# A change to a kernel

A Trainium2 kernel in raw Bass. Each change is traced through the code before it is run; then its result is given, and at the end why.

## The inputs

From the reference program:

~~~python
D_MODEL = 1024
BATCH = 1
SEQ = 512
DEPTH = 1
N_MIXERS = 4
N_SSD_LAYERS = (DEPTH + N_MIXERS - 1) // N_MIXERS
N_GLA_LAYERS = (DEPTH + N_MIXERS - 2) // N_MIXERS
N_RWKV_LAYERS = (DEPTH + N_MIXERS - 3) // N_MIXERS
N_S5_LAYERS = (DEPTH + N_MIXERS - 4) // N_MIXERS
DEEPNORM_ALPHA = (2 * DEPTH) ** 0.25
DEEPNORM_BETA = (8 * DEPTH) ** -0.25
LN_EPS = 1e-5
RMS_EPS = 1e-5
SSD_D_INNER = 2 * D_MODEL
SSD_HEAD_DIM = 64
SSD_N_HEADS = SSD_D_INNER // SSD_HEAD_DIM
SSD_N_GROUPS = 4
SSD_D_STATE = 128
SSD_CONV = 4
SSD_CHUNK = 64
SSD_CONV_DIM = SSD_D_INNER + 2 * SSD_N_GROUPS * SSD_D_STATE
SSD_IN_DIM = SSD_D_INNER + SSD_CONV_DIM + SSD_N_HEADS
GLA_N_HEADS = 4
GLA_D_K = D_MODEL // 2
GLA_D_V = D_MODEL
GLA_GATE_RANK = 16
GLA_TAU = 16.0
GLA_CHUNK = 64
GLA_IN_DIM = 2 * GLA_D_K + 2 * GLA_D_V + GLA_GATE_RANK
RWKV_HEAD_DIM = 64
RWKV_N_HEADS = D_MODEL // RWKV_HEAD_DIM
RWKV_DECAY_LORA = 64
RWKV_A_LORA = 64
RWKV_GATE_LORA = 160
RWKV_GN_EPS = 64e-5
TOP_K = 2
~~~

The reference program's inputs, by name, type and shape:

~~~text
x: float32 [1, 512, 1024]
c: float32 [1, 1024]
ada_w: float32 [1, 1024, 6144]
ada_b: float32 [1, 6144]
ln1_g: float32 [1, 1024]
ln1_b: float32 [1, 1024]
ln2_g: float32 [1, 1024]
ln2_b: float32 [1, 1024]
ssd_w_in: float32 [1, 1024, 5152]
ssd_conv_w: float32 [1, 4, 3072]
ssd_conv_b: float32 [1, 3072]
ssd_dt_bias: float32 [1, 32]
ssd_a_log: float32 [1, 32]
ssd_d: float32 [1, 32]
ssd_norm_g: float32 [1, 2048]
ssd_w_out: float32 [1, 2048, 1024]
gla_w_in: float32 [0, 1024, 3088]
gla_w_gate: float32 [0, 16, 512]
gla_b_gate: float32 [0, 512]
gla_norm_g: float32 [0, 1024]
gla_w_out: float32 [0, 1024, 1024]
rwkv_mu: float32 [0, 6, 1024]
rwkv_w_in: float32 [0, 3, 1024, 1024]
rwkv_w0: float32 [0, 1024]
rwkv_w_w1: float32 [0, 1024, 64]
rwkv_w_w2: float32 [0, 64, 1024]
rwkv_a0: float32 [0, 1024]
rwkv_w_a1: float32 [0, 1024, 64]
rwkv_w_a2: float32 [0, 64, 1024]
rwkv_w_g1: float32 [0, 1024, 160]
rwkv_w_g2: float32 [0, 160, 1024]
rwkv_k_k: float32 [0, 1024]
rwkv_k_a: float32 [0, 1024]
rwkv_r_k: float32 [0, 16, 64]
rwkv_gn_g: float32 [0, 1024]
rwkv_gn_b: float32 [0, 1024]
rwkv_w_out: float32 [0, 1024, 1024]
s5_w_in: float32 [0, 1024, 1024]
s5_a_re: float32 [0, 64, 64]
s5_a_im: float32 [0, 64, 64]
s5_log_dt: float32 [0, 64]
s5_b_re: float32 [0, 64, 64, 16]
s5_b_im: float32 [0, 64, 64, 16]
s5_c_re: float32 [0, 64, 16, 64]
s5_c_im: float32 [0, 64, 16, 64]
s5_d: float32 [0, 1024]
s5_w_glu: float32 [0, 1024, 2048]
s5_w_out: float32 [0, 1024, 1024]
moe_w_up: float32 [1, 16, 1024, 2048]
moe_w_down: float32 [1, 16, 1024, 1024]
router_w: float32 [1024, 16]
router_b: float32 [16]
~~~

## The kernel

This version passes the check below. Parts that the changes do not touch are left out, as marked.

~~~python
from contextlib import ExitStack
import numpy as np
import concourse.bass as bass
from concourse import mybir
F32 = mybir.dt.float32
F32R = mybir.dt.float32r
I32 = mybir.dt.int32
ALU = mybir.AluOpType
ACT = mybir.ActivationFunctionType
AX = mybir.AxisListType
ds = bass.ds
P = 128
D = 1024
T = 512
DC = D // P
# ... lines 16 to 23 left out
XBC = 2
# ... lines 25 to 30 left out
ALPHA = 2.0 ** 0.25
EPS = 1e-5
MU = DC + DC // 2
CONSTS = 16
# ... lines 35 to 43 stand in the diff
          d_skip, norm_g, w_out, w_up, w_down, router_w, router_b, out):
    ctx = ExitStack()
    with ctx:
        def space(stack, name, words, dtype):
            whole = stack.enter_context(nc.sbuf_tensor(name, [P, words], dtype))
            top = [0]
            def place(n, at=None):
                if at is None:
                    at = top[0]
                    top[0] += n
                assert at + n <= words, (name, at + n)
                return whole[:, at:at + n]
# ... lines 56 to 59 left out
        place = space(ctx, "both", 10174 + TT, F32)
        ident = place(P)
        ones = place(P)
        causal = place(P)
        before = place(P)
# ... lines 65 to 68 left out
        modc = place(2 * DC)
        rowa, rowb = modc[:, 0:DC], modc[:, DC:]
# ... lines 71 to 73 left out
        cact = place(DC)
# ... lines 75 to 83 left out
        oacc = place(TT * D).rearrange("p (t n) -> p t n", t=TT)
# ... lines 85 to 90 left out
        modr = place(4 * D).rearrange("p (g n) -> p g n", g=4)
        both = place
        nblk_i = ctx.enter_context(nc.sbuf_tensor("nblk_i", [1, 2], I32))
        h2d = nc.dram_tensor("h2d", (T, D), F32).ap()
        ydram = nc.dram_tensor("ydram", (ROWS, D), F32).ap()
        half = ExitStack()
        space(half, "below", 21000, F32)
        place = space(half, "raw", 2 * DC * D, F32)
        raw = place(2 * DC * D).rearrange("p (i n) -> p i n", i=DC)
        half.close()
        half = ExitStack()
        place = space(half, "ssd_r", 2 * DC * T + 4 * D + 2 * 4 * T + G * T + HG, F32R)
        hin = place(2 * DC * T).rearrange("p (s k t) -> p s k t", s=2, k=DC)
        wsplit = place(4 * D).rearrange("p (u s n) -> p u s n", u=2, s=2)
# ... lines 105 to 107 left out
        wopen = [wsplit[:, 0], wsplit[:, 1], ysplit[:, :, 2:4, :].rearrange("p s k t -> p s (k t)"),
                 acg.rearrange("p (s g) t -> p s (g t)", s=2)]
        place = space(half, "ssd", 23724, F32)
        stage = place(2 * D).rearrange("p (u n) -> p u n", u=2)
        adaA_at = place.top[0]
        xT = place(4 * T).rearrange("p (k t) -> p k t", k=4)
        bT = place(T)
        cT = place(T)
        conv = place(2 * T).rearrange("p (s t) -> p s t", s=2)
        yT = place(4 * T).rearrange("p (k t) -> p k t", k=4)
# ... lines 118 to 124 stand in the diff
        m_at = place.top[0]
        mh = place(4 * T).rearrange("p (h c t) -> p h c t", h=4, c=TT)
        ch = place(4 * 3 * P).rearrange("p (h t) -> p h t", h=4)
# ... lines 128 to 135 left out
        acc = place(D)
        ada = place(2 * D).rearrange("p (s n) -> p s n", s=2)
        hraw = ada.rearrange("p s (h t) -> p (s h) t", h=2)
        pieces = [ada[:, 0, :], ada[:, 1, :], conv.rearrange("p s t -> p (s t)"), ch.rearrange("p h t -> p (h t)")[:, 0:D],
                  ebc.rearrange("p s t -> p (s t)"), place(D, state_at)]
        diag = [place(D, state_at + D).rearrange("p (k n) -> p k n", k=DC),
# ... lines 142 to 146 left out
        wlate = [hin[:, 0, 0:4, :].rearrange("p k t -> p (k t)").rearrange("p (s n) -> p s n", s=2),
# ... lines 148 to 151 left out
        accA = place(2 * D, state_at)
        wdt = place(DC * 32, m_at).rearrange("p (k n) -> p k n", k=DC)
        dtsplit = [ysplit[:, part, 0, 0:DC * 32].rearrange("p (k n) -> p k n", k=DC) for part in range(2)]
# ... lines 155 to 161 left out
        place = space(half, "moe", 21000, F32)
        hid = place(D)
        sgate = place(D)
# ... lines 165 to 167 left out
        xt = place(TT * D).rearrange("p (t n) -> p t n", t=TT)
        lnr = place(2 * D).rearrange("p (a n) -> p a n", a=2)
        ring = [place(2 * D, at) for at in (ring_at + 10 * D, ring_at + 12 * D, ring_at, ring_at + 2 * D, ring_at + 6 * D, ring_at + 8 * D)]
        place.top[0] = ring_at + 14 * D
        lnr2 = ring[0].rearrange("p (a n) -> p a n", a=2)
        x1 = oacc
        h2f = [oacc[:, t, :] for t in range(TT)]
        xg = place(D)
        yblk = place(D)
        first = [lnr[:, 0, :], lnr[:, 1, :], ring[4][:, 0:D], ring[5][:, 0:D]]
        second = [xg, hid, ring[4][:, D:], ring[5][:, D:]]
# ... lines 179 to 197 left out
        place = space(half, "moe_r", 21200, F32R)
        wr = place(PARTS * 4 * D).rearrange("p (u s n) -> p u s n", u=PARTS, s=2)
# ... lines 200 to 205 left out
        place = space(half, "moe_i", 2 * (BLOCKS + 2) + 2, I32)
# ... lines 207 to 210 left out
        ps = ctx.enter_context(nc.psum_tensor("ps", [P, 8, 512], F32))
        bank = lambda i: ps[:, i, :]
# ... lines 213 to 215 left out
        ld_c, ld_small, ld_x, ld_wdt, ld_b0, ld_bg, ld_ln, ld_r, ld_out = sems("ld_c ld_small ld_x ld_wdt ld_b0 ld_bg ld_ln ld_r ld_out")
        s_const, s_cols, s_acc0, s_adaA, s_modp, s_rowp, s_rowc = sems("s_const s_cols s_acc0 s_adaA s_modp s_rowp s_rowc")
        s_xtp, s_hraw, s_hinh, s_hinl, s_hinv = sems("s_xtp s_hraw s_hinh s_hinl s_hinv")
# ... lines 219 to 236 left out
        ld_adaA = [sem(f"ld_adaA{i}") for i in range(DC)]
        ld_ada = [sem(f"ld_ada{i}") for i in range(2)]
        ld_u = [sem(f"ld_u{i}") for i in range(2)]
# ... lines 240 to 248 stand in the diff
        turn_bank = lambda h: 6 + h % 2
        x_banks = (0, 6, 7, 1)
        row_bank = (2, 4, 6, 0)
# ... lines 252 to 269 left out
        def moe_loads(b, i):
            return 16 * (MU // RING) * b + 16 * (i // RING)
        @block.sync
        def _(sp):
# ... lines 274 to 305 stand in the diff
            def ada_piece(g, k):
                sp.wait_ge(s_adau, DC * g + max(k, 1))
                sp.dma_start(ada[:, k % 2, :], adaA_v[:, k, ds(g * D + 2 * D, D)]).then_inc(ld_ada[k % 2], 16)
            def mod_piece(k):
# ... lines 310 to 315 left out
                sp.dma_start(pieces[k], adaA_v[:, k, ds((G - 1) * D + 2 * D, D)]).then_inc(ld_adaA[k], 16)
            def last_turn():
# ... lines 318 to 327 left out
                sp.dma_start(acc[0:1, :], ada_b[0:1, ds(g * D + 2 * D, D)]).then_inc(ld_bg, 16)
# ... lines 329 to 339 left out
                for t in range(TT):
                    sp.dma_start(xt[:, t, :], x[0, t * P:(t + 1) * P, :]).then_inc(ld_x, 16)
                load_o(2)
                load_o(3)
                for i, row in enumerate((ln1_g, ln1_b)):
                    sp.dma_start(lnr[:, i, :], row[0:1, :].broadcast_to([P, D])).then_inc(ld_ln, 16)
                for k in range(3, DC - 2):
                    mod_piece(k)
            def turn(g):
# ... lines 349 to 352 left out
                sp.dma_start(acc[0:1, :], ada_b[0:1, ds(g * D + 2 * D, D)]).then_inc(ld_bg, 16)
# ... lines 354 to 375 left out
            def load_up(e, i):
                sp.dma_start(ring[i % RING], up_v[ds(e, 1), :, i, :].rearrange("a p n -> p (a n)")).then_inc(ld_w[i % RING], 16)
            def load_down(e, j, last=False):
                i = (0 if last else DC) + j
                sp.dma_start(ring[i % RING].rearrange("p (k n) -> p k n", k=2),
# ... lines 381 to 388 stand in the diff
                load_raw(i)
            sp.wait_ge(s_wo, TT)
            load_up(1, 4)
            load_up(1, 5)
# ... lines 393 to 402 left out
            for t in range(TT):
                sp.wait_ge(s_h2f, t + 1)
                sp.dma_start(h2d[t * P:(t + 1) * P, :], oacc[:, t, :]).then_inc(ld_h2, 16)
# ... lines 406 to 410 left out
            def load_rest(b, up_e, dn_e):
                for i in range(DC if isinstance(b, int) else RING, MU):
                    if isinstance(b, int) and i == DC:
                        sp.wait_ge(s_x1p, 2 * TT)
                    sp.wait_ge(s_wl, moe_unit(b, i) - RING + 1)
# ... lines 416 to 419 left out
            def load_next(b, up_n):
                for i in range(RING):
                    sp.wait_ge(s_wl, moe_unit(b, MU + i) - RING + 1)
# ... lines 423 to 429 left out
            for j in range(4):
                sp.wait_ge(s_wl, moe_unit(final, MU + j) - RING + 1)
# ... lines 432 to 434 left out
            for t in range(TT):
# ... lines 436 to 439 left out
                sp.dma_start(first[t], ydram[t * P:(t + 1) * P, :]).then_inc(ld_y[t], 16)
                sp.dma_start(second[t], ydram[T + t * P:T + (t + 1) * P, :]).then_inc(ld_y[t], 16)
                if t == 2:
                    sp.wait_ge(s_wl, moe_unit(final, MU + 1))
                    for i, row in enumerate((ln2_g, ln2_b)):
                        sp.dma_start(lnr2[:, i, :], row[0:1, :].broadcast_to([P, D])).then_inc(ld_ln, 16)
# ... lines 446 to 453 left out
        def _(pool):
            pool.memset(ones, 1.0).then_inc(s_const, 1)
# ... lines 456 to 461 left out
            sel_of = lambda out, op, base, pattern, cm: pool.affine_select(out=out, in_=ones[:, 0:out.free_size()], compare_op=op, fill=0.0, base=base, pattern=pattern, channel_multiplier=cm)
# ... lines 463 to 478 left out
            def unit_low(u, slot, to=None):
                to = wsplit[:, slot] if to is None else to
                pool.wait_ge(s_uh, u + 1)
                pool.tensor_tensor(to[:, 1, :], stage[:, slot, :], to[:, 0, :].bitcast(F32), ALU.subtract).then_inc(s_ul, 1)
            def hin_low(k):
# ... lines 484 to 497 stand in the diff
            pool.wait_ge(s_ul, NT)
            pool.wait_ge(s_unit, OPEN)
            pool.memset(acg[64:128].bitcast(F32), 0.0).then_inc(s_dtpool, 1)
# ... lines 501 to 505 left out
            pool.wait_ge(s_xtp, DC)
            pool.memset(oacc, 0.0).then_inc(s_const, 1)
            pool.wait_ge(s_const, CONSTS + 1)
            for a in range(2):
                pool.dma_start(ydram.rearrange("(a t p) n -> p a t n", a=2, p=P)[:, a], oacc).then_inc(ld_zero, 16)
# ... lines 511 to 515 left out
            def turn(g, last):
                heads_after = {1: (0, 1), 2: (2,), 3: (3,), 4: (4, 5), 5: (6, 7)}
                for i in range(TU - (XU if last else 0)):
                    unit_low(TU * g + (XU + i), i % 2, wlate[i - 6] if last and i >= 6 else None)
# ... lines 520 to 533 left out
            def gather(n):
# ... lines 535 to 538 left out
                pool.sem_inc(s_ready, 1)
                pool.indirect_dma_start(xg, None, h2d, bass.IndirectOffsetOnAxis(ap=gix, axis=0),
                                        bounds_check=T - 1, oob_is_err=False).then_inc(ld_g, 16)
            def select(n):
# ... lines 543 to 545 left out
                pool.sem_inc(s_ready, 1)
# ... lines 547 to 549 left out
            def scatter(n, rows):
# ... lines 551 to 554 left out
                pool.sem_inc(s_ready, 1)
# ... lines 556 to 586 left out
            pool.sem_inc(s_ready, 1)
# ... lines 588 to 591 left out
            pool.sem_inc(s_first, 1)
            pool.wait_ge(s_wl, moe_unit(final + 1, 0) + 1)
            pool.sem_inc(s_ready, 1)
            for t in range(TT):
                pool.wait_ge(ld_y[t], 48 if t == 0 else 32)
# ... lines 597 to 603 left out
        def _(act):
            act.sem_inc(s_e, 1)
# ... lines 606 to 615 left out
            act.activation(cact, ccol, ACT.Silu).then_inc(s_cols, 1)
            def unit_high(u, slot, nth):
                act.wait_ge(ld_u[slot], 16 * nth)
                if isinstance(u, int) and u < XU:
                    if u >= OPEN:
                        act.wait_ge(s_unit, u - OPEN + 1)
                    to = wopen[u % OPEN]
                else:
# ... lines 624 to 653 stand in the diff
            act.activation(dtv[1][0:32], dtv[1][0:32], ACT.Exp, scale=-1.0).then_inc(s_prea, 1)
            unit_high(4, 0, 3)
            act.wait_ge(s_pre, 2)
# ... lines 657 to 659 left out
            act.activation(dtv[2][0:32], dtv[4][0:32], ACT.Exp, scale=-1.0).then_inc(s_prea, 1)
            def turn_unit(g, i):
                unit_high(TU * g + (XU + i), i % 2, TU // 2 * g + (XU // 2 + i // 2 + 1))
            def conv0(g, i):
# ... lines 664 to 668 left out
                act.activation(conv[:, i % 2, :], bank(open_bank(i) if isinstance(g, int) and g == 0 else i % 2), ACT.Identity, bias=gtaps[:, 4, i:i + 1],
                               scale=gtaps[:, 3, i:i + 1]).then_inc(s_cv0, 1)
            def silu(g, i):
                act.wait_ge(s_cv, NT * g + i + 1)
                to = bT if i == 0 else cT if i == 1 else xT[:, i - XBC, :]
                act.activation(to, conv[:, i % 2, :], ACT.Silu).then_inc(s_silu, 1)
            def zcopy(g, i):
                act.wait_ge(s_unit, unit_z(g, i) + 1)
                act.activation(yT[:, i, :], bank(i % 2), ACT.Identity).then_inc(s_zc, 1)
# ... lines 678 to 688 left out
            def turn(g, last):
                turn_unit(g, 1)
                act.wait_ge(s_btr, g + 1)
                act.activation(btok, bank4(5), ACT.Identity).then_inc(s_btok, 1)
# ... lines 693 to 724 left out
                for q in range(4):
                    act.activation(ysplit[:, 0, q, :], yT[:, q, :], ACT.Identity, scale=gnd[:, 0, q:q + 1]).then_inc(s_yh, 1)
# ... lines 727 to 734 left out
                if last:
                    act.wait_ge(s_abc, HG * G)
                    for i in (6, 7):
                        act.wait_ge(ld_u[i % 2], 16 * (TU // 2 * g + (XU // 2 + i // 2 + 1)))
                        act.activation(wlate[i - 6][:, 0, :], stage[:, i % 2, :], ACT.Identity).then_inc(s_uh, 1)
# ... lines 740 to 753 left out
            act.activation(ysplit[0:32, 0, 1, :], stk[0:32], ACT.Identity).then_inc(s_prea, 1)
# ... lines 755 to 770 left out
            def half_rows(h):
# ... lines 772 to 774 left out
                act.activation(preT[h % 4], bank4(turn_bank(h)), ACT.Identity).then_inc(s_h2tc, 1)
            def deviation(t):
                act.wait_ge(s_var1, t + 1)
                act.activation(rstd[:, t:t + 1], mv[:, t, 1:2], ACT.Sqrt, bias=epsc).then_inc(s_sd1, 1)
# ... lines 779 to 786 left out
            def fold_copy(i):
                act.wait_ge(s_rws, 2 + i)
                n = i % 2
                act.activation(modr[:, 2 - i // 2, n * 512:(n + 1) * 512], bank(fold_bank[i]), ACT.Identity).then_inc(s_fold, 1)
            def normalise(t):
                act.wait_ge(s_shift, t + 1)
                act.wait_ge(s_h2t, TT + t + 1)
                act.activation(xt[:, t, :], xt[:, t, :], ACT.Identity, bias=shift[:, t:t + 1], scale=rstd[:, t:t + 1]).then_inc(s_nrm, 1)
            def high(b, i):
                act.wait_ge(ld_w[i % RING], moe_loads(b, i))
# ... lines 797 to 800 left out
                act.activation(wr[:, part_slot(i), 0, :], ring[i % RING], ACT.Identity).then_inc(s_wh, 1)
            act.sem_inc(s_wh, AHEAD + DC + 4)
            act.sem_inc(s_hTh, 2)
            act.sem_inc(s_xeh, 2)
# ... lines 805 to 818 left out
            def rows_high(n, j):
                act.wait_ge(s_xgt, 2 * n + j + 1)
                act.activation(xe[:, 0, 4 * j:4 * j + 4, :], bank4(4 + j), ACT.Identity).then_inc(s_xeh, 1)
            def hidden_high(n, j, to):
                act.wait_ge(s_hp, 2 * n + j + 3)
                act.activation(to[:, 0, 4 * j:4 * j + 4, :], bank4(4 + j), ACT.Identity).then_inc(s_hTh, 1)
# ... lines 825 to 831 left out
            def moe_first():
# ... lines 833 to 835 left out
                act.activation(extra, bank4(4), ACT.Identity).then_inc(s_xeh, 1)
# ... lines 837 to 865 left out
            for k in range(4):
                op = act.activation(xfull[:, k, :], ps[:, 4, k * P:(k + 1) * P], ACT.Identity, bias=rowb[:, k:k + 1], scale=rowa[:, k:k + 1])
            op.then_inc(s_xfa, 1)
            act.wait_ge(s_fold, 4)
            act.activation(lnr, lnr, ACT.Identity, scale=ALPHA).then_inc(s_fold, 1)
# ... lines 871 to 880 left out
            act.activation(rows2[:, 0, :], yblk, ACT.Identity).then_inc(s_lasth, 1)
            for t in range(TT):
                act.wait_ge(s_var1, TT + t + 1)
                act.activation(rstd[:, t:t + 1], mv[:, t, 1:2], ACT.Sqrt, bias=epsc).then_inc(s_sd1, 1)
                if t < TT - 1:
                    act.wait_ge(s_shift, TT + t + 1)
                    act.activation(first[t], first[t], ACT.Identity, scale=rstd[:, t:t + 1]).then_inc(s_nrm, 1)
        @block.vector
        def _(dve):
            for s in (s_oacc, s_var, s_stu, s_adau, s_yl, s_bcu, s_ye):
                dve.sem_inc(s, 1)
            dve.memset(accA, 0.0).then_inc(s_acc0, 1)
            dve.wait_ge(s_acc0, 1)
            dve.memset(accA[32:33, D:2 * D], 1.0).then_inc(s_acc0, 1)
            dve.memset(acc, 0.0).then_inc(s_accz, 1)
            dve.wait_ge(s_const, CONSTS)
            dve.tensor_copy(gmask[32:64, :], gmask[0:32, :]).then_inc(s_rowc, 1)
            dve.tensor_reduce(every8, ident.rearrange("p (a j) -> p j a", j=HG), AX.X, ALU.add).then_inc(s_rowc, 1)
            dve.wait_ge(s_rowc, 2)
# ... lines 900 to 927 stand in the diff
                dve.tensor_copy(gtaps[:, :, 2:NT], taps[:, :, ds(4 * g, 4)]).then_inc(s_gtap, 1)
                dve.wait_ge(s_gtap, 3 * g + 3)
            def xbc_tile(g, i):
                dve.wait_ge(s_cv0, NT * g + i + 1)
                for n, k in enumerate((2, 1, 0)):
# ... lines 933 to 935 left out
                    op = dve.scalar_tensor_tensor(conv[:, i % 2, s:], ps[:, open_bank(i) if isinstance(g, int) and g == 0 else i % 2, 0:T - s], gtaps[:, k, i:i + 1],
# ... lines 937 to 953 left out
            def ada_piece(g, k):
# ... lines 955 to 959 left out
                dve.scalar_tensor_tensor(acc, ada[:, k % 2, :], cact[:, k:k + 1], acc, ALU.mult, ALU.add).then_inc(s_adau, 1)
# ... lines 961 to 990 left out
            def centre_weights():
                dve.wait_ge(s_rws, 1)
                link(dve.tensor_reduce(sums2, ps[:, 5, 0:2 * DC * E].rearrange("p (a k e) -> p a e k", a=2, k=DC), AX.X, ALU.add))
                dve.scalar_tensor_tensor(rwc, sums2[:, 0, :].unsqueeze(1).broadcast_to([P, DC, E]), -1.0 / D, rwpb[:, 0], ALU.mult, ALU.add).then_inc(s_rwc, 1)
            def residual(n, t):
                cols = slice(n * 512, (n + 1) * 512)
                i = n * TT + t
                o, to = oacc[:, t, cols], xt[:, t, cols]
# ... lines 999 to 1002 left out
                dve.scalar_tensor_tensor(to, to, ALPHA, o, ALU.mult, ALU.add).then_inc(s_prex, 1)
# ... lines 1004 to 1018 left out
            def turn(g, last):
# ... lines 1020 to 1077 left out
                if last:
                    router_weights()
                    dve.wait_ge(ld_x, 16 + 16 * TT)
# ... lines 1081 to 1138 left out
            def scale(t):
# ... lines 1140 to 1147 left out
            def low(b, i):
                dve.wait_ge(s_wh, moe_unit(b, i) + 1)
                dve.tensor_tensor(wr[:, part_slot(i), 1, :], ring[i % RING], wr[:, part_slot(i), 0, :].bitcast(F32), ALU.subtract).then_inc(s_wl, 1)
            dve.sem_inc(s_wl, AHEAD + DC + 4)
            dve.sem_inc(s_hid, 2)
            dve.sem_inc(s_xel, 3)
# ... lines 1154 to 1244 left out
            def hidden_low(n, j, to):
                dve.wait_ge(s_hTh, 2 * n + j + 3)
                h = slice(4 * j, 4 * j + 4)
                dve.tensor_tensor(to[:, 1, h, :], bank4(4 + j), to[:, 0, h, :].bitcast(F32), ALU.subtract).then_inc(s_hTl, 1)
# ... lines 1249 to 1300 left out
            for r in range(1, ROUNDS):
                these = slice(r * E, (r + 1) * E)
# ... lines 1303 to 1325 left out
            def finish(t):
# ... lines 1327 to 1331 left out
                if t == TT - 1:
                    dve.wait_ge(s_shift, 2 * TT)
                    for n in range(2):
                        cols = slice(n * 512, (n + 1) * 512)
# ... lines 1336 to 1343 left out
        def _(pe):
            mm = nc.tensor.matmul
            pe.wait_ge(s_const, CONSTS)
# ... lines 1347 to 1353 stand in the diff
            def small_rows():
                pe.wait_ge(ld_small, 16 * 8)
# ... lines 1356 to 1371 stand in the diff
            def tile(u, slot, to):
                pe.wait_ge(s_ul, u + 1)
                wh, wl = parts(slot, DC, P)
                for k in range(DC):
                    mm(to, wh[:, k, :], hin[:, 0, k, :], start=(k == 0), stop=False)
                    mm(to, wh[:, k, :], hin[:, 1, k, :], start=False, stop=False)
                    op = mm(to, wl[:, k, :], hin[:, 0, k, :], start=False, stop=(k == DC - 1))
                op.then_inc(s_unit, 1)
            def xbc_tile(g, i):
                if isinstance(g, int) and g == 0:
                    pe.wait_ge(s_hraw, DC - 1 + i % 2)
# ... lines 1383 to 1386 left out
                tile(unit_x(g, i), i % 2, bank(open_bank(i) if isinstance(g, int) and g == 0 else i % 2))
            def z_tile(g, i):
                if i >= 2:
                    pe.wait_ge(s_zc, ZT * g + i - 1)
                elif i == 0:
                    pe.wait_ge(s_xw, 3 * g + 1)
# ... lines 1393 to 1448 stand in the diff
            pe.wait_ge(s_rowc, 6)
            acl = acg.rearrange("p g (c t) -> p (g c) t", t=P)
            for j in range(HG):
                op = mm(ps[:, 2, j * 16:(j + 1) * 16], every8r[:, j:j + 1].broadcast_to([P, P]), acl[:, :, P - 1], start=True, stop=True)
# ... lines 1453 to 1457 left out
            def acum_rows(g, h):
# ... lines 1459 to 1462 left out
                mm(bank(2 + h % 2), every8r[:, h:h + 1].broadcast_to([P, P]),
                   acg[:, ds(g, 1), :].rearrange("p a t -> p (a t)"), start=True, stop=True).then_inc(s_abc, 1)
            def state_sum(g, k):
# ... lines 1466 to 1470 left out
                mm(bank(5), btok[:, k, :], xw[:, k, :], start=True, stop=True).then_inc(s_st, 1)
            def y_pair(g, q):
# ... lines 1473 to 1479 left out
                for k in range(TT):
                    for hh in range(2):
                        h = 2 * q + hh
                        o = ps[hh * HD:(hh + 1) * HD, 6 + q % 2, k * P:(k + 1) * P]
                        op = mm(o, xdt[:, k, h * HD:(h + 1) * HD], mh[:, h % 4, k, :], start=True, stop=(k == 0))
                        if k:
# ... lines 1486 to 1492 stand in the diff
            def project(n, t):
                i = n * TT + t
                if i == 0:
# ... lines 1496 to 1500 left out
                for kk in range(2):
# ... lines 1502 to 1504 left out
                    for k2 in range(2):
                        k = 2 * kk + k2
                        wh, wl = (part[:, s, k2 * 512:(k2 + 1) * 512] for s in range(2))
                        yh, yl = (ysplit[:, s, k, t * P:(t + 1) * P] for s in range(2))
                        mm(bank(wo_bank(i)), yh, wh, start=(k == 0), stop=False)
                        mm(bank(wo_bank(i)), yh, wl, start=False, stop=False)
                        op = mm(bank(wo_bank(i)), yl, wh, start=False, stop=(k == 3))
# ... lines 1512 to 1520 left out
            def half_logits(h):
# ... lines 1522 to 1525 left out
                for k in range(4):
                    op = mm(ps[:, 5, t * E:(t + 1) * E], preT[h % 4][:, k, :], rwc[:, 4 * n + k, :], start=(h == 0 and k == 0), stop=(h == 2 * TT - 1 and k == 3))
                op.then_inc(s_lg, 1)
            def fold_row(i):
# ... lines 1530 to 1535 left out
                mm(bank(fold_bank[i]), ones, diag[i // 2][:, 4 * n:4 * n + 4, :].rearrange("p k n -> p (k n)"), start=True, stop=True).then_inc(s_rws, 1)
# ... lines 1537 to 1546 left out
            def last_tiles():
# ... lines 1548 to 1550 left out
                mm(ps[:, 5, 0:2 * DC * E], ones, rwpb.rearrange("p a k e -> p (a k e)"), start=True, stop=True).then_inc(s_rws, 1)
# ... lines 1552 to 1577 left out
            def turn(g, last):
# ... lines 1579 to 1622 left out
                if not last:
                    pe.wait_ge(s_adau, DC * g + DC + 1)
                    pe.wait_ge(s_e, HG * g + HG + 1)
                    for n in range(2):
                        mm(bank(2 + n), ones, acc[:, n * 512:(n + 1) * 512], start=True, stop=True).then_inc(s_bc, 1)
# ... lines 1628 to 1643 left out
                for q in range(0 if last else OU):
# ... lines 1645 to 1648 left out
                    wh, wl = parts(q % 2, 2, 512)
                    for t in range(TT):
# ... lines 1651 to 1653 left out
                        for k2 in range(2):
# ... lines 1655 to 1657 left out
                            op = mm(bank(out_bank(t)), ysplit[:, 1, k, tt], wh[:, k2, :], start=False, stop=(k == 3))
# ... lines 1659 to 1666 left out
            mm(ps[:, 7, 0:(TT + 1) * E], ones, cum.rearrange("p t e -> p (t e)"), start=True, stop=False)
            mm(ps[:, 7, 0:TT * E], before, mask.rearrange("p t e -> p (t e)"), start=False, stop=True).then_inc(s_pos, 1)
            mod_piece(DC - 1)
            pe.wait_ge(ld_bg, 16 * G)
            for n in range(2):
                mm(bank(2 + n), ones, acc[:, n * 512:(n + 1) * 512], start=False, stop=True).then_inc(s_bc, 1)
            def slot_rows(n):
                pe.wait_ge(s_sel, n + 1)
                for t in range(TT):
                    op = mm(ps[:, 6 if isinstance(n, int) and n == 0 else 4, 0:4], sel[:, t, :], tabc[:, t, 0:4], start=(t == 0), stop=(t == TT - 1))
# ... lines 1677 to 1692 left out
            def products(to, xh, xl, wh, wl, start, stop):
                n = range(len(to))
                for i in n:
                    mm(to[i], xh, wh[i], start=start, stop=False)
                for i in n:
                    mm(to[i], xh, wl[i], start=False, stop=False)
                for i in n:
                    op = mm(to[i], xl, wh[i], start=False, stop=stop)
                return op
            def down(u, j, first_bank, rows):
                slot = part_slot(j)
                pe.wait_ge(s_wl, u + 1)
                for kk in range(2):
                    k = 2 * j + kk
                    cols = [[wr[:, slot, s, kk * D + n * 512:kk * D + (n + 1) * 512] for n in range(2)] for s in range(2)]
                    op = products([bank(first_bank), bank(first_bank + 1)], rows[:, 0, k, :], rows[:, 1, k, :], cols[0], cols[1], k == 0, k == DC - 1)
                op.then_inc(s_wu, 1)
            def raw_unit(i, banks, rows=None):
                x = xfull if rows is None else rows
                for n in banks:
                    op = mm(bank(n), x[:, i, :], raw[:, i, n * 512:(n + 1) * 512], start=(i == 0), stop=(rows is None and i == DC - 1))
# ... lines 1714 to 1726 stand in the diff
                        pe.wait_ge(s_idx, 2)
                        slot_rows(2)
                for i in (6, 7):
                    op = raw_unit(i, range(2))
                op.then_inc(s_gate0, 1)
                turn_rows(1)
                for i in (6, 7):
# ... lines 1734 to 1740 stand in the diff
                        pe.wait_ge(s_gate, 2)
                        raw_unit(i, range(2), extra)
                        pe.wait_ge(s_hid, 4)
# ... lines 1744 to 1789 left out
            pe.sem_inc(s_wu, AHEAD)
            pe.sem_inc(s_hp, 2)
# ... lines 1792 to 1853 left out
~~~

## The check

Each version is built for the chip and then run in the instruction-level simulator with its race detector on. The run must end, and the outputs must be finite and agree with the reference within bounds. A version can fail by a data race, a semaphore race, a deadlock, NaN or inf, wrong values, a read of memory that it has not written, or a refusal by the build. The simulator fills memory that was never written with NaN and refuses most reads of bytes that still belong to an earlier tile. The race detector takes semaphore waits and drains, with what follows from them, as order. Queue order serves between TensorE's matmuls and transposes, except in the row-tile case below; on another engine it does not order a compute instruction's write after an earlier compute instruction's read, whatever the distance. It also counts as data races, when nothing orders them, two engines on one PSUM bank and 32-partition quadrant, reads included; two matmuls from different row tiles of one tiling mode into one bank and quadrant; and two Pool instructions in which different Q7 cores both read or both write the same 16 partitions, the cores being counted from each operand's start partition. A wait on an engine's compute instruction covers its earlier compute instructions. Most reads of SBUF or PSUM bytes last written under another tensor's name are refused, padding included.

## Change 1, to the kernel above

~~~diff
--- before.py
+++ after.py
@@ -35,9 +35,8 @@
 RING = 6
 PARTS = 4
 AHEAD = 8
-PAIR = 2 * P
+HALF = D // 2
 OPEN = 4
-SUMMED = 6
 ROWS = 2 * T
 BLOCKS = ROUNDS * E
 def build(nc, x, c, ada_w, ada_b, ln1_g, ln1_b, ln2_g, ln2_b, w_in, conv_w, conv_b, dt_bias, a_log,
@@ -118,7 +117,7 @@
         btok = place(TT * NS).rearrange("p (c n) -> p c n", c=TT)
         xdt = place(TT * GW).rearrange("p (c n) -> p c n", c=TT)
         xw = place(3 * GW).rearrange("p (c n) -> p c n", c=3)
-        adaA = [place(2 * DC * PAIR, adaA_at + j * 2 * DC * PAIR).rearrange("p (k a n) -> p k a n", k=DC, a=2) for j in (0, 1, 2, 0)]
+        adaA = [place(D, adaA_at + j % 12 * D).rearrange("p (a n) -> p a n", a=2) for j in range(2 * DC)]
         cbm = place(TT * P).rearrange("p (c t) -> p c t", c=TT)
         seg = place(2 * T).rearrange("p (s c t) -> p s c t", s=2, c=TT)
         ebc = place(2 * T).rearrange("p (s t) -> p s t", s=2)
@@ -240,9 +239,9 @@
         ld_y = [sem(f"ld_y{i}") for i in range(TT)]
         ld_w = [sem(f"ld_w{i}") for i in range(RING)]
         ld_raw = [sem(f"ld_raw{i}") for i in range(2)]
+        half_ld = lambda h, k: (ld_adaA, ld_w + ld_raw)[h][k]
         x_bank = lambda k: 6 + k % 2
         open_bank = lambda i: (0, 1, 4, 5, 6, 7)[i]
-        pair_columns = lambda a, j: a.rearrange("p (a n) -> p a n", a=2)[:, :, j * PAIR:(j + 1) * PAIR]
         fold_bank = (0, 4, 1, 0)
         wo_bank = lambda i: (0, 1, 4)[i % 3]
         out_bank = lambda t: (6, 7, 2, 3)[t]
@@ -274,32 +273,32 @@
             sp.dma_start(ccol, c.rearrange("a (p k) -> p (a k)", k=DC)).then_inc(ld_c, 16)
             adaA_v = ada_w.rearrange("l (p k) n -> p (l k) n", k=DC)
             x_v = x.rearrange("a (t p) n -> p (a t) n", p=P)
-            def load_pair(j):
-                for h in range(2):
-                    ks = slice(h * DC // 2, (h + 1) * DC // 2)
-                    for a in range(2):
-                        sp.dma_start(adaA[j][:, ks, a], adaA_v[:, ks, a * D + j * PAIR:a * D + (j + 1) * PAIR]).then_inc(ld_adaA[2 * j + h], 16)
-            load_pair(0)
-            sp.dma_start(oacc[:, :, 0:PAIR], x_v[:, :, 0:PAIR]).then_inc(ld_y[0], 16)
-            sp.wait_ge(s_acc0, 2)
-            sp.dma_start(accA[0:1, :], ada_b[0:1, 0:2 * D]).then_inc(ld_b0, 16)
             w_v = w_in.rearrange("l (k p) n -> p (l k) n", p=P)
+            half_v = ada_w.rearrange("l (p k) (a n) -> p (l k) a n", k=DC, a=6)
+            def load_half(h, k):
+                sp.dma_start(adaA[h * DC + k], half_v[:, k, 0:2, h * HALF:(h + 1) * HALF]).then_inc(half_ld(h, k), 16)
             def load_tile(u, slot, col):
                 if not (isinstance(u, int) and u < 2):
                     sp.wait_ge(s_ul, u - 1)
                 sp.dma_start(stage[:, slot, :].rearrange("p (k n) -> p k n", k=DC), w_v[:, :, ds(col, P)]).then_inc(ld_u[slot], 16)
             def load_x(g, i):
                 load_tile(unit_x(g, i), i % 2, g * NS + (COL_B, COL_C)[i] if i < XBC else g * GW + (COL_X + (i - XBC) * P))
+            load_half(0, 0)
             load_x(0, 0)
+            sp.wait_ge(s_acc0, 2)
+            sp.dma_start(accA[0:1, :], ada_b[0:1, 0:2 * D]).then_inc(ld_b0, 16)
+            for k in range(1, DC):
+                load_half(0, k)
+            sp.dma_start(oacc[:, :, 0:HALF], x_v[:, :, 0:HALF]).then_inc(ld_y[0], 16)
             load_x(0, 1)
-            sp.dma_start(oacc[:, :, PAIR:], x_v[:, :, PAIR:]).then_inc(ld_x, 16)
-            load_pair(1)
-            load_pair(2)
+            sp.dma_start(oacc[:, :, HALF:], x_v[:, :, HALF:]).then_inc(ld_x, 16)
+            for k in range(4):
+                load_half(1, k)
             load_x(0, 2)
             load_x(0, 3)
-            sp.wait_ge(s_adaA, SUMMED)
-            sp.wait_ge(s_modp, 1)
-            load_pair(3)
+            sp.wait_ge(s_adaA, 4)
+            for k in range(4, DC):
+                load_half(1, k)
             load_x(0, 4)
             load_x(0, 5)
             wo_v = w_out.rearrange("l (g k p) n -> p (l g) k n", p=P, k=4)
@@ -381,8 +380,8 @@
                              dn_v[ds(e, 1), :, 2 * j:2 * j + 2, :].rearrange("a p k n -> p (a k) n")).then_inc(ld_w[i % RING], 16)
             def load_raw(i, e=0):
                 sp.dma_start(raw[:, i, :], up_v[e, :, i, :]).then_inc(ld_raw[i // 4], 16)
-            for i in range(RING):
-                sp.sem_inc(ld_w[i], 16 if i >= 4 else 32)
+            for i in range(4):
+                sp.sem_inc(ld_w[i], 16)
             sp.wait_ge(s_yl, 4 * G + 1)
             sp.wait_ge(s_adap, 3)
             for i in range(4):
@@ -484,14 +483,14 @@
                 pool.wait_ge(s_hinh, k + 1)
                 pool.tensor_tensor(hin[:, 1, k, :], hraw[:, k % 4, :], hin[:, 0, k, :].bitcast(F32), ALU.subtract).then_inc(s_hinl, 1)
             unit_low(0, 0, wopen[0])
-            unit_low(1, 1, wopen[1])
             hin_low(0)
             hin_low(2)
+            unit_low(1, 1, wopen[1])
             unit_low(2, 0, wopen[2])
             unit_low(3, 1, wopen[3])
-            hin_low(4)
             pool.wait_ge(s_dth, 1)
             pool.tensor_tensor(dtsplit[1], wdt, dtsplit[0].bitcast(F32), ALU.subtract).then_inc(s_dtpool, 1)
+            hin_low(4)
             hin_low(6)
             unit_low(4, 0)
             unit_low(5, 1)
@@ -624,30 +623,23 @@
                     act.wait_ge(s_unit, u - 1)
                     to = wsplit[:, slot]
                 act.activation(to[:, 0, :], stage[:, slot, :], ACT.Identity).then_inc(s_uh, 1)
-            modcol = lambda k, a: modc[:, 4 * (k // 2) + 2 * a + k % 2:4 * (k // 2) + 2 * a + k % 2 + 1]
-            def hin_pair(p):
-                act.wait_ge(s_modp, p + 1)
-                act.activation(modc[:, 4 * p:4 * p + 4], ps[:, 2, 4 * p:4 * p + 4], ACT.Identity).then_inc(s_cols, 1)
-                act.wait_ge(s_cols, p + 2)
-                for k in (2 * p, 2 * p + 1):
-                    act.wait_ge(s_xtp, k + 1)
-                    if k >= 4:
-                        act.wait_ge(s_hinv if k % 2 else s_hinl, k // 2 - 1)
-                    act.activation(hraw[:, k % 4, :], bank(x_bank(k)), ACT.Identity, bias=modcol(k, 0), scale=modcol(k, 1)).then_inc(s_hraw, 1)
-                    act.wait_ge(s_hraw, k + 1)
-                    act.activation(hin[:, 0, k, :], hraw[:, k % 4, :], ACT.Identity).then_inc(s_hinh, 1)
+            def hin_high(k):
+                act.wait_ge(s_hraw, k + 1)
+                act.activation(hin[:, 0, k, :], hraw[:, k % 4, :], ACT.Identity).then_inc(s_hinh, 1)
+            unit_high(0, 0, 1)
             act.wait_ge(ld_small, 16 * 8)
             act.activation(aneg[0:32, :], aneg[0:32, :], ACT.Exp).then_inc(s_prea, 1)
-            unit_high(0, 0, 1)
+            hin_high(0)
+            hin_high(1)
             unit_high(1, 1, 1)
-            hin_pair(0)
-            hin_pair(1)
+            hin_high(2)
+            hin_high(3)
             unit_high(2, 0, 2)
             unit_high(3, 1, 2)
-            hin_pair(2)
             act.wait_ge(ld_wdt, 16)
             act.activation(dtsplit[0], wdt, ACT.Identity).then_inc(s_dth, 1)
-            hin_pair(3)
+            for k in range(4, DC):
+                hin_high(k)
             act.wait_ge(s_dtp, 1)
             act.activation(dtv[0][0:32], ps[0:32, 3, :], ACT.Identity, bias=dtb[0:32]).then_inc(s_prea, 1)
             act.wait_ge(s_pre, 1)
@@ -900,28 +892,38 @@
             dve.tensor_copy(every8r, every8).then_inc(s_rowc, 1)
             dve.wait_ge(s_cols, 1)
             dve.wait_ge(ld_b0, 16)
-            def column_sums(j, k):
-                if k % (DC // 2) == 0:
-                    dve.wait_ge(ld_adaA[2 * j + k // (DC // 2)], 32)
+            def column_sums(h, k):
+                dve.wait_ge(half_ld(h, k), 16)
                 if k:
-                    dve.wait_ge(s_adaA, SUMMED * j + k)
-                to = pair_columns(accA, j)
-                dve.scalar_tensor_tensor(to, adaA[j][:, k], cact[:, k:k + 1], to, ALU.mult, ALU.add).then_inc(s_adaA, 1)
+                    dve.wait_ge(s_adaA, DC * h + k)
+                to = accA.rearrange("p (a n) -> p a n", a=2)[:, :, h * HALF:(h + 1) * HALF]
+                dve.scalar_tensor_tensor(to, adaA[h * DC + k], cact[:, k:k + 1], to, ALU.mult, ALU.add).then_inc(s_adaA, 1)
+            def hin_raw(k):
+                dve.wait_ge(s_xtp, k + 1)
+                if k >= 4:
+                    dve.wait_ge(s_hinv if k % 2 else s_hinl, k // 2 - 1)
+                i = k // 4 * DC + k % 4
+                dve.tensor_scalar(hraw[:, k % 4, :], bank(x_bank(k)), modc[:, i + 4:i + 5], modc[:, i:i + 1], ALU.mult, ALU.add).then_inc(s_hraw, 1)
             def hin_low(k):
                 dve.wait_ge(s_hinh, k + 1)
                 dve.tensor_tensor(hin[:, 1, k, :], hraw[:, k % 4, :], hin[:, 0, k, :].bitcast(F32), ALU.subtract).then_inc(s_hinv, 1)
-            for j in range(DC // 2):
-                for k in range(SUMMED):
-                    column_sums(j, k)
-                    if j and k == DC // 2 - 1:
-                        hin_low(2 * j - 1)
-                if j == 0:
+            for h in range(2):
+                for k in range(DC):
+                    column_sums(h, k)
+                if h == 0:
                     dve.wait_ge(s_rowp, 3)
                     dve.tensor_copy(taps, ps[:, 3, 0:120].rearrange("p (k j) -> p k j", k=5)).then_inc(s_rowc, 1)
                     dve.tensor_copy(normg32, ps[:, 3, 128:160]).then_inc(s_rowc, 1)
                     dve.tensor_copy(dskip, ps[:, 3, 192:208]).then_inc(s_rowc, 1)
-                    dve.wait_ge(s_rowc, 6)
-            hin_low(DC - 1)
+                dve.wait_ge(s_modp, h + 1)
+                dve.tensor_copy(modc[:, DC * h:DC * (h + 1)], ps[:, 2, DC * h:DC * (h + 1)]).then_inc(s_rowc, 1)
+                dve.wait_ge(s_rowc, 7 + h)
+                hin_raw(4 * h)
+                hin_raw(4 * h + 1)
+                hin_low(4 * h + 1)
+                hin_raw(4 * h + 2)
+                hin_raw(4 * h + 3)
+                hin_low(4 * h + 3)
             def xbc_taps(g):
                 dve.tensor_copy(gtaps[:, :, 0:1], taps[:, :, ds(g + 16, 1)]).then_inc(s_gtap, 1)
                 dve.tensor_copy(gtaps[:, :, 1:2], taps[:, :, ds(g + 20, 1)]).then_inc(s_gtap, 1)
@@ -1347,7 +1349,7 @@
             def x_chunk(k):
                 if k >= 2:
                     pe.wait_ge(s_hraw, k - 1)
-                pe.wait_ge(ld_y[0] if k < 2 else ld_x, 16)
+                pe.wait_ge(ld_y[0] if k < 4 else ld_x, 16)
                 for t in range(TT):
                     op = nc.tensor.transpose(ps[:, x_bank(k), t * P:(t + 1) * P], oacc[:, t, k * P:(k + 1) * P], ident)
                 op.then_inc(s_xtp, 1)
@@ -1356,16 +1358,13 @@
                 nc.tensor.transpose(ps[:, 3, 0:120], rows[0:120, 0, :], ident[0:120, 0:120]).then_inc(s_rowp, 1)
                 nc.tensor.transpose(ps[:, 3, 128:160], rows[0:32, 1, :], ident[0:32, 0:32]).then_inc(s_rowp, 1)
                 mm(ps[:, 3, 192:208], halves[0:2, :], dsrow[0:2, :], start=True, stop=True).then_inc(s_rowp, 1)
-            def mod_columns(p):
-                pe.wait_ge(s_cols, p + 1)
-                pe.wait_ge(ld_adaA[2 * p + 1], 32)
-                for i in range(SUMMED, DC):
-                    for n in range(4):
-                        mm(ps[:, 2, 4 * p + n:4 * p + n + 1], adaA[p][:, i, n // 2, n % 2 * P:(n % 2 + 1) * P], cact[:, i:i + 1], start=(i == SUMMED and n == 0), stop=False)
-                pe.wait_ge(s_adaA, SUMMED * (p + 1))
-                for n in range(4):
-                    j = n // 2 * DC + 2 * p + n % 2
-                    op = mm(ps[:, 2, 4 * p + n:4 * p + n + 1], accA[:, j * P:(j + 1) * P], ones[:, 0:1], start=False, stop=(n == 3))
+            def mod_columns(h):
+                pe.wait_ge(s_adaA, DC * (h + 1))
+                if h:
+                    pe.wait_ge(s_rowc, 7)
+                for n in range(DC):
+                    j = n // 4 * DC + 4 * h + n % 4
+                    op = mm(ps[:, 2, DC * h + n:DC * h + n + 1], accA[:, j * P:(j + 1) * P], ones[:, 0:1], start=True, stop=True)
                 op.then_inc(s_modp, 1)
             def parts(slot, k, n):
                 return wsplit[:, slot, 0, :].rearrange("p (k n) -> p k n", k=k), wsplit[:, slot, 1, :].rearrange("p (k n) -> p k n", k=k)
@@ -1393,56 +1392,46 @@
                 else:
                     pe.wait_ge(s_xdt, TT * g + 4)
                 tile(unit_z(g, i), i % 2, bank(i % 2))
-            def open_columns(to, wh, wl, p):
-                for k in (2 * p, 2 * p + 1):
+            def open_chunks(to, wh, wl, h):
+                for k in range(4 * h, 4 * h + 4):
                     pe.wait_ge(s_hinv if k % 2 else s_hinl, k // 2 + 1)
                     mm(to, wh[:, k, :], hin[:, 0, k, :], start=(k == 0), stop=False)
                     mm(to, wh[:, k, :], hin[:, 1, k, :], start=False, stop=False)
                     op = mm(to, wl[:, k, :], hin[:, 0, k, :], start=False, stop=(k == DC - 1))
                 return op
-            def open_tile(i, p):
-                if p == 0:
+            def open_tile(i, h):
+                if h == 0:
                     pe.wait_ge(s_ul, i + 1)
                 wh, wl = (wopen[i][:, s, :].rearrange("p (k n) -> p k n", k=DC) for s in range(2))
-                op = open_columns(bank(open_bank(i)), wh, wl, p)
-                if p == DC // 2 - 1:
+                op = open_chunks(bank(open_bank(i)), wh, wl, h)
+                if h:
                     op.then_inc(s_unit, 1)
-            def open_step(p):
-                if p == 0:
+            def open_step(h):
+                if h == 0:
                     pe.wait_ge(s_dtpool, 1)
                     pe.wait_ge(s_rowc, 6)
-                op = open_columns(ps[0:32, 3, :], dtsplit[0], dtsplit[1], p)
-                if p == DC // 2 - 1:
+                op = open_chunks(ps[0:32, 3, :], dtsplit[0], dtsplit[1], h)
+                if h:
                     op.then_inc(s_dtp, 1)
+            small_rows()
             x_chunk(0)
             x_chunk(1)
-            small_rows()
             mod_columns(0)
             x_chunk(2)
             x_chunk(3)
             open_tile(0, 0)
-            open_tile(1, 0)
-            mod_columns(1)
             x_chunk(4)
             x_chunk(5)
-            open_tile(0, 1)
-            open_tile(1, 1)
+            open_tile(1, 0)
             open_tile(2, 0)
-            open_tile(2, 1)
-            mod_columns(2)
+            open_tile(3, 0)
+            open_step(0)
+            mod_columns(1)
             x_chunk(6)
             x_chunk(7)
-            open_tile(3, 0)
-            open_tile(3, 1)
-            open_tile(0, 2)
-            open_tile(1, 2)
-            mod_columns(3)
-            open_tile(2, 2)
-            open_tile(3, 2)
-            for p in range(DC // 2):
-                open_step(p)
+            open_step(1)
             for i in range(OPEN):
-                open_tile(i, 3)
+                open_tile(i, 1)
             for i in range(OPEN, NT):
                 xbc_tile(0, i)
             pe.wait_ge(s_dtpool, 2 + G)
@@ -1486,7 +1475,7 @@
                             op = mm(o, state[:, k - 1, h * HD:(h + 1) * HD], ch[:, h % 4, (k - 1) * P:k * P], start=False, stop=True)
                 op.then_inc(s_y, 1)
             def mod_piece(k):
-                pe.wait_ge(ld_adaA[k], 16 * 3)
+                pe.wait_ge(ld_adaA[k], 16 * 2)
                 for n in range(2):
                     op = mm(bank(2 + n), cact[:, k:k + 1].broadcast_to([P, P]), pieces[k][:, n * 512:(n + 1) * 512], start=(k == 0), stop=False)
                 op.then_inc(s_adap, 1)
@@ -1714,13 +1703,13 @@
                 return op
             def moe_first():
                 pe.wait_ge(s_xfa, 1)
-                pe.wait_ge(ld_raw[0], 16 * 4)
+                pe.wait_ge(ld_raw[0], 16 * 5)
                 for i in range(4):
                     raw_unit(i, range(4)).then_inc(s_wu, 1)
                     if i == 1:
                         slot_rows(1)
                 pe.wait_ge(s_xfd, 1)
-                pe.wait_ge(ld_raw[1], 16 * 4)
+                pe.wait_ge(ld_raw[1], 16 * 5)
                 for i in (4, 5):
                     raw_unit(i, range(4)).then_inc(s_wu, 1)
                     if i == 4:
@@ -1734,7 +1723,7 @@
                     raw_unit(i, range(2, 4)).then_inc(s_wu, 1)
             def moe_second():
                 b = 1
-                pe.wait_ge(ld_raw[0], 16 * 8)
+                pe.wait_ge(ld_raw[0], 16 * 9)
                 pe.wait_ge(s_xeh, 3)
                 for i in range(4):
                     if i == 0:
~~~

### Trace

1. Hunks in order.
- Constants: PAIR and SUMMED go, HALF = 512 arrives.
- `adaA`: 16 views of 1024 words over 12 slots.
- `half_ld`: ld_adaA for h=0, ld_w + ld_raw for h=1.
- SP: half loads, x split at column 512, one wait s_adaA >= 4.
- SP: the sem_inc on ld_w shrinks.
- Pool: hin_low and unit_low reordered.
- ACT: hin_pair becomes hin_high, with no PSUM read.
- DVE: new column_sums, modc copy and hin_raw.
- PE: x_chunk wait, mod_columns, open order in two halves.
- PE counts: mod_piece 2, ld_raw 5, 5, 9.

2. Space. The old extent was 3 × 2·8·256 = 12288 words; the new one is 12 × 1024 = 12288. The views stay inside bytes the passing kernel used. `half_v[:, k, 0:2, h*HALF:...]` is [128, 2, 512], and so is `adaA[h*DC+k]`. Shapes match, and the last dim is contiguous.

3. Slot reuse. Which loads land on live data? h=1, k=0..3 take j=8..11, fresh slots. h=1, k=4..7 take j=12..15, slots 0..3, last read by column_sums(0,0..3). `sp.wait_ge(s_adaA, 4)` stands before them, and s_adaA counts one per sum, so the fourth reader has finished. PE no longer reads adaA.

4. Later tenants. conv sits at words 3072..4095, slot 3, last read by column_sums(1,7). ACT writes conv only after hin_high(7), which waits s_hraw >= 8, a DVE instruction after that sum. Ordered.

5. Load semaphores. ld_adaA[k]: 16 from the half, 16 from the piece, 32 in all; mod_piece waits 16*2. ld_w[0..3]: 16 from DMA plus 16 from sem_inc = 32 as before. ld_w[4..5]: 16 from DMA = 16 as before. So ACT's unit (1,4), waiting moe_loads = 32, still needs its own load. ld_raw[0]: 16 + 4·16 = 80 = 16*5, and the second batch gives 144 = 16*9. ld_raw[1]: 80. Further ld_raw waits in left-out lines cannot be judged.

6. Can the SP sem_inc on ld_w meet DVE's wait of 16 early? It stands after the turns, whose ada_piece waits on s_adau reach DVE work behind all column_sums. By then that wait has passed and the DMA is complete. Nor are two loads on one of these semaphores in flight together.

7. Sums. accA as [p, 2, 1024] sliced at h*512 takes both a-parts. k>0 waits s_adaA >= 8h+k, so each read-modify-write follows its predecessor; (1,0) touches the other columns. The memset order reaches DVE through `ld_b0`, issued by SP after s_acc0 >= 2. cact is covered by s_cols >= 1.

8. mod_columns(h). It waits 8, then 16. For h=1, n=0 gives j=4, n=4 gives j=12, n=7 gives j=15; outputs are bank 2 columns 8..15. Each is a complete start/stop group. By the Trainium skill's PSUM page, start clears bits and not data, so neighbouring columns keep their values. The DVE copy of columns 0..7 against PE's second write of bank 2: `pe.wait_ge(s_rowc, 7)`. Count: three setup increments, three for taps, normg32 and dskip, then the copy is 7. Right.

9. The second copy (s_rowc = 8) against PE's next bank 2 write, which waits only 6? In between, open_step(1) waits s_hinv >= 4, a DVE instruction after the copy. Ordered.

10. hin_raw indices. k=0: shift column 0, scale column 4. k=5: i = 8+1 = 9, scale 13, which is mod_columns(1) n=1 and n=5, chunk 5 of each part. k=7: 11 and 15. Multiply then add equals the old scale and bias, and the 1.0 in row 32 of accA still adds to the scale half. A PSUM input with [P,1] SBUF scalars is legal on VectorE. modc is read after s_rowc >= 7+h, so the same-engine read-after-write has its wait.

11. hraw reuse. k=4 waits s_hinl >= 1: Pool read slot 0, after waiting on ACT's read. k=5 waits s_hinv >= 1, hin_low(1). k=6: s_hinl >= 2. k=7: s_hinv >= 2. All four slots are released by both readers.

12. Banks 6 and 7. x_chunk(2) waits s_hraw >= 1, x_chunk(7) waits 6; each is the read two chunks earlier. xbc_tile 4 waits 7 and tile 5 waits 8, covering hin_raw(6) and hin_raw(7). x_chunk 0..3 read columns 0..511, exactly the ld_y[0] load; 4..7 wait ld_x.

13. Bank 3. DVE reads taps after s_rowp >= 3; open_step(0) waits s_rowc >= 6. The removed DVE wait of 6 is subsumed by 7 before gtaps reads taps. Open tiles in 0, 1, 4, 5 start once at k=0 and continue at k=4; nothing between writes those banks.

14. Deadlock, first half. SP issues all h=0 halves and tiles 0 and 1 after only s_acc0. PE: small_rows, chunks 0 and 1, mod_columns(0), chunk 2 on s_hraw 1, chunk 3 on s_hraw 2. ACT: unit 0, high 0, 1, unit 1, high 2, 3. Pool: unit_low 0, hin_low 0, 2, unit_low 1. DVE: raw 0, 1, low 1, raw 2, 3, low 3. Each request names an earlier item of the other queue. Tile 2 needs s_ul >= 1 and tile 3 needs 2, both available before PE asks for s_ul 3 and 4.

15. Second half. Pool's dt split needs ACT's dtsplit, which precedes high(4). PE then passes open_step(0) and mod_columns(1). DVE's second sums need loads SP issues after tile 3 and s_adaA 4, neither of which needs mod_columns(1). x_chunk(6) waits s_hraw 5, following that copy. No cycle.

16. ada over hraw: s_adau starts at 1, so does SP overwrite early? Tile 6 needs s_ul >= 5, hence ACT's unit_high(4) after s_dtp, after PE's s_hinv 4 and s_hinl 4. Turn-opening lines are partly left out, but that chain is intact.

17. Dropped totals: s_cols ends at 1, s_modp at 2, s_adaA at 16, and every printed waiter was rewritten. Hidden waits on them, or on s_rowc, are not visible.

18. Weighing: no printed fault. The riskiest new access is the reload of slots 0..3, closed by `sp.wait_ge(s_adaA, 4)`; next is the second bank 2 write, closed by `pe.wait_ge(s_rowc, 7)`. The remaining doubt is hidden semaphore users. Forecast: the version is expected to pass.

Verdict before the run: it passes the check (chance of passing: 87 in 100).

### Result

The version passed the check.

## Why change 1 passed

A near version failed with a semaphore race:

~~~text
SemaphoreRace: SP (I-67) increments semaphore 232:ld_adaA0 from 16 to 32 and is not ordered after DVE (I-1855)'s wait for it >= 16, which can be met by SP (I-53) (incremented it to 16) and also by this update: on hardware the wait may pass after either.
~~~

From that version to this one:

~~~diff
--- before.py
+++ after.py
@@ -240,4 +240,5 @@
         ld_w = [sem(f"ld_w{i}") for i in range(RING)]
         ld_raw = [sem(f"ld_raw{i}") for i in range(2)]
+        half_ld = lambda h, k: (ld_adaA, ld_w + ld_raw)[h][k]
         x_bank = lambda k: 6 + k % 2
         open_bank = lambda i: (0, 1, 4, 5, 6, 7)[i]
@@ -276,5 +277,5 @@
             half_v = ada_w.rearrange("l (p k) (a n) -> p (l k) a n", k=DC, a=6)
             def load_half(h, k):
-                sp.dma_start(adaA[h * DC + k], half_v[:, k, 0:2, h * HALF:(h + 1) * HALF]).then_inc(ld_adaA[k], 16)
+                sp.dma_start(adaA[h * DC + k], half_v[:, k, 0:2, h * HALF:(h + 1) * HALF]).then_inc(half_ld(h, k), 16)
             def load_tile(u, slot, col):
                 if not (isinstance(u, int) and u < 2):
@@ -380,6 +381,6 @@
             def load_raw(i, e=0):
                 sp.dma_start(raw[:, i, :], up_v[e, :, i, :]).then_inc(ld_raw[i // 4], 16)
-            for i in range(RING):
-                sp.sem_inc(ld_w[i], 16 if i >= 4 else 32)
+            for i in range(4):
+                sp.sem_inc(ld_w[i], 16)
             sp.wait_ge(s_yl, 4 * G + 1)
             sp.wait_ge(s_adap, 3)
@@ -893,5 +894,5 @@
             dve.wait_ge(ld_b0, 16)
             def column_sums(h, k):
-                dve.wait_ge(ld_adaA[k], 16 * (h + 1))
+                dve.wait_ge(half_ld(h, k), 16)
                 if k:
                     dve.wait_ge(s_adaA, DC * h + k)
@@ -1475,5 +1476,5 @@
                 op.then_inc(s_y, 1)
             def mod_piece(k):
-                pe.wait_ge(ld_adaA[k], 16 * 3)
+                pe.wait_ge(ld_adaA[k], 16 * 2)
                 for n in range(2):
                     op = mm(bank(2 + n), cact[:, k:k + 1].broadcast_to([P, P]), pieces[k][:, n * 512:(n + 1) * 512], start=(k == 0), stop=False)
@@ -1703,5 +1704,5 @@
             def moe_first():
                 pe.wait_ge(s_xfa, 1)
-                pe.wait_ge(ld_raw[0], 16 * 4)
+                pe.wait_ge(ld_raw[0], 16 * 5)
                 for i in range(4):
                     raw_unit(i, range(4)).then_inc(s_wu, 1)
@@ -1709,5 +1710,5 @@
                         slot_rows(1)
                 pe.wait_ge(s_xfd, 1)
-                pe.wait_ge(ld_raw[1], 16 * 4)
+                pe.wait_ge(ld_raw[1], 16 * 5)
                 for i in (4, 5):
                     raw_unit(i, range(4)).then_inc(s_wu, 1)
@@ -1723,5 +1724,5 @@
             def moe_second():
                 b = 1
-                pe.wait_ge(ld_raw[0], 16 * 8)
+                pe.wait_ge(ld_raw[0], 16 * 9)
                 pe.wait_ge(s_xeh, 3)
                 for i in range(4):
~~~

The weakest place is the pair of loads per row `k`: half 0 and half 1. SP issues `load_half(1, k)` for k = 0 to 3 with no wait on DVE's `column_sums` between them and `load_half(0, k)`; the one DVE wait near them, `sp.wait_ge(s_acc0, 2)`, covers only the memsets of `accA`. The line that keeps this right is `half_ld = lambda h, k: (ld_adaA, ld_w + ld_raw)[h][k]`: each half has its own semaphore, and DVE waits `half_ld(h, k), 16`.

The near version put both on `ld_adaA[k]`. SP I-67 raised `ld_adaA0` from 16 to 32 while nothing ordered it after DVE I-1855's wait for 16. I-53 and I-67 are likely `load_half(0, 0)` and `load_half(1, 0)`. The rule behind the message: an increment that a wait does not count, but by which the wait can also be met, must be ordered after that wait or after the increments that the wait counts. The Trainium skill's DMA page gives the chip reason: completions of two DMAs in flight on one semaphore can fill the count before the first has landed.

The borrowed semaphores stay counted: `ld_w[0..3]` 16 + 16 = 32, `ld_w[4..5]` 16, `ld_raw[0]` 80 then 144, `ld_raw[1]` 80. Their later increments follow DVE's waits: tile 6 needs `s_ul` at 5, Pool's unit 4 follows ACT's after `s_dtp`, and PE's last `open_step` needs `s_hinv` at 4.

The trace in hindsight. The forecast was right. Steps 5 and 6 decided it: they recount the moved semaphores and ask whether a later increment can meet DVE's wait of 16. One clause is false and harmless: step 17 says that every printed waiter was rewritten, yet `dve.wait_ge(s_cols, 1)` stands unchanged, and the total of 1 still meets it. Step 6 asks this for `ld_w` only; the piece's second increment of `ld_adaA[k]` is closed by step 16's chain, which the trace did not apply to it. Step 18 ranks the reload of slots 0 to 3 first, whereas the near run points to the semaphore split. Step 6 rests partly on left-out calls of `ada_piece`, step 16 on left-out turn openings, step 17 on unseen waiters. The pass settles, for the simulator, the hidden users of `ld_raw`, `s_cols`, `s_modp`, `s_adaA` and `s_rowc`.

To carry over. When loads are split so that two transfers per index may be in flight and a wait counts only the first one's increment, check that each has its own semaphore or that the second increment is ordered after the first one's wait or after the first increment. When a semaphore is borrowed, recount every later wait and preset on it.
